# A change to a kernel

A Trainium2 kernel in raw Bass. Each change is traced through the code before it is run; then its result is given, and at the end why.

## The inputs

From the reference program:

~~~python
D_MODEL = 1024
BATCH = 1
SEQ = 512
DEPTH = 2
N_MEM = 256
BLOCK_Q = 128
MIX_WIDTH = D_MODEL
MEM_WIDTH = D_MODEL // 4
MAIN_WIDTH = MIX_WIDTH - MEM_WIDTH
MEM_HEADS = 4
MEM_DIM = MEM_WIDTH // MEM_HEADS
MLA_V = 64
MLA_HEADS = MAIN_WIDTH // MLA_V
MLA_NOPE = 64
MLA_ROPE = 32
MLA_QK = MLA_NOPE + MLA_ROPE
Q_LORA = 384
KV_LORA = 256
ROPE_THETA = 10000.0
MAX_POS_OFFSET = 4096
FOX_DIM = 64
FOX_HEADS = MAIN_WIDTH // FOX_DIM
EPS = 1e-6
N_A = (DEPTH + 1) // 2
N_B = DEPTH // 2
A_IN = Q_LORA + KV_LORA + MLA_ROPE + MEM_WIDTH + MIX_WIDTH
B_IN = 3 * MAIN_WIDTH + FOX_HEADS + MEM_WIDTH + MIX_WIDTH
CHUNK = 64
HGRN_BLOCK = 16
SB_BLOCK = 128
N_EVEN = (DEPTH + 1) // 2
N_ODD = DEPTH // 2
A_HEADS = 4
A_DK = 128
A_DV = 128
A_QK = A_HEADS * A_DK
A_V = A_HEADS * A_DV
B_HEADS = 4
B_HD = 128
B_WIDTH = B_HEADS * B_HD
P_EVEN = 2 * A_QK + 2 * A_V + 3 * B_WIDTH
MIX_EVEN = A_V + B_WIDTH
C_HEADS = 8
C_DQK = 64
C_DV = 128
C_QK = C_HEADS * C_DQK
C_V = C_HEADS * C_DV
def setup_inputs(seed=0):
    out = dict(first_inputs(seed))
    for name, value in second_inputs(seed + 1).items():
        if name != "x":
            out[name + "_2"] = value
    return out
def setup_inputs(seed=0):
    import zlib
    import numpy as np
    out = dict(_drawn_inputs(seed))
    spreads = {}
    factors = {'norm_pre': 2.839,
     'norm_post': 4.898,
     'mem_norm': 8.0,
     'q_norm_a': 6.825,
     'kv_norm_a': 4.431,
     'ada_b_2': 2.892,
     'norm_mix_g_2': 8.0,
     'norm_ffn_g_2': 8.0,
     'hgrn_norm_g_2': 8.0,
     'odd_conv_b_2': 64.0,
     'odd_norm_g_2': 64.0,
     'ffn_conv_b_2': 21.402,
     'final_g_2': 8.195,
     'odd_conv_w_2': 5.505}
    for name, (base, spread) in spreads.items():
        noise = np.random.default_rng([zlib.crc32(name.encode()), seed]).standard_normal(out[name].shape)
        drawn = base * np.exp(spread * noise) if base else spread * noise
        out[name] = jnp.asarray(drawn.astype(out[name].dtype))
    for name, factor in factors.items():
        out[name] = (out[name] * factor).astype(out[name].dtype)
    return out
~~~

## The kernel

This version passes the check below. Parts that the changes do not touch are left out, as marked.

~~~python
from contextlib import ExitStack
import numpy as np
import concourse.bass as bass
from concourse import mybir
P = 128
S = 512
NB = S // P
D = 1024
KT = D // P
M = 256
DEPTH = 2
EPS = 1e-6
# ... lines 13 to 16 left out
HD = 64
# ... lines 18 to 23 left out
GROUP = 32
RING = 3
SPLIT = 2
BY_GROUP = 5
CHUNK = 256
PIECES = 8
OUT_BY_ACT = ((0, 1, 2, 3), (0, 2))
ROT = 6
# ... lines 32 to 46 left out
VEC_ROWS = {}
for _tile, _names in enumerate([
# ... lines 49 to 55 left out
    for _n, _k in _names:
        VEC_ROWS[_n] = (_tile, _at, _k)
        _at += _k
# ... lines 59 to 65 stand in the diff
    _at += _k
C_ID, C_ONE, C_NINCL, C_NONE, C_CAUSAL, C_ROT, C_FREQ = 0, 128, 256, 384, 512, 640, 768
C_COLS = 769
HG_LEVELS = [1, 2, 4, 8, 16, 32, 64]
# ... lines 70 to 77 left out
    half = ROPE // 2
# ... lines 79 to 89 left out
    before = np.where(t <= s, -1e30, 0.0).astype(np.float32)
    return np.concatenate([c, m.reshape(P, -1), before], axis=1)
def weight_plan(a):
    def k8(name, w, lo, hi):
        v = w.rearrange("(t p) n -> p t n", p=P)
        return [(name, v[:, :, c:min(c + CHUNK, hi)], KT, min(CHUNK, hi - c)) for c in range(lo, hi, CHUNK)]
    plan = []
    ada = [("ada", c[1], KT, CHUNK) for l in range(DEPTH) for c in k8("ada", a["ada_w_2"][l], 0, 6 * D)]
    def add(chunks, behind=()):
        for n, c in enumerate(chunks):
# ... lines 100 to 112 stand in the diff
         ("q_nope", q[:, :, 6:HEADS, 0:NOPE], 3, (HEADS - 6) * NOPE)])
    kv = a["w_kv_up_a"][0].rearrange("(t p) (h n) -> p t h n", p=P, n=NOPE + HD)
    add([("kv_up", kv[:, :, :, 0:NOPE], 2, MAIN), ("kv_up", kv[:, :, :, NOPE:NOPE + HD], 2, MAIN)])
    add(k8("out_a", a["w_out"][0], 0, D), (0, 1, 1, 1))
    w = a["w_in_b"][0]
    gates = k8("in_b.gate", w, 2572, 3596)
# ... lines 119 to 123 left out
    for name, lo, behind in (("qa", 0, (0, 1)), ("fa", 512, (1, 1)), ("ia", 1024, (1, 1)), ("qb", 2048, ()), ("kb", 2560, ()),
                          ("vb", 3072, ()), ("ga", 1536, (1, 1))):
# ... lines 126 to 130 left out
        for lo, hi in FFN_PARTS:
# ... lines 132 to 148 left out
TURNED = 3
# ... lines 150 to 164 left out
        self.eng, self.seen = eng, {}
    def wait_ge(self, sem, value):
        if self.seen.get(sem.name, 0) < value:
            self.eng.wait_ge(sem, value)
            self.seen[sem.name] = value
class Chain:
    def __init__(self, eng, sem):
        self.eng, self.sem, self.n = eng, sem, 0
# ... lines 173 to 180 left out
def two_block_kernel(nc, a, out):
    plan = weight_plan(a)
    landing = []
    for n, (_, src, kt, _) in enumerate(plan):
        landing.append((landing[n - RING] if n >= RING else 0) + 16 * (kt if len(src.shape) == 4 else 1))
    with ExitStack() as ctx:
        def sb(name, shape, dt=F32):
            return ctx.enter_context(nc.sbuf_tensor(name, shape, dt))
        def sem(name):
            return ctx.enter_context(nc.semaphore(name))
        banks = [ctx.enter_context(nc.psum_tensor(f"bank{n}", [P, S], F32)) for n in range(8)]
        ssq_bank, mod_bank = banks[ROT], banks[ROT + 1]
        x = sb("x", [P, KT, S])
        ring = sb("ring", [P, RING, KT * CHUNK])
# ... lines 195 to 199 left out
        vecs = sb("vecs", [P, VEC_TILES * P])
# ... lines 201 to 204 left out
        sq = sb("sq", [P, 2, S])
# ... lines 206 to 216 left out
        wh = sb("wh", [P, SPLIT, KT * CHUNK], F32R)
        wl = sb("wl", [P, SPLIT, KT * CHUNK], F32R)
        slab = sb("slab", [P, 120 * 256])
        base = nc.sbuf_base - 120 * 1024
        def at(name, kb, *shape, dt=F32):
            return nc.alloc_sbuf_tensor_at(name, [P, *shape], dt, offset=base + int(kb * 1024))
        def pair(name, kh, kl, *shape):
            return at(name + "h", kh, *shape, dt=F32R), at(name + "l", kl, *shape, dt=F32R)
        ident = consts[:, C_ID:C_ID + P]
# ... lines 226 to 231 left out
        turned_sums = consts[:, C_CAUSAL:C_CAUSAL + 2 * SUMS]
        freq = consts[:, C_FREQ:C_FREQ + 1]
# ... lines 234 to 246 stand in the diff
        cqs, ckvs, kr = pair("cqs", 80, 86, 3, S), pair("ckvs", 92, 96, 2, S), at("kr", 100, S)
        rt, qr = at("rt", 48, 4, S), at("qr", 106, HEADS * ROPE // P, S)
# ... lines 249 to 251 left out
        qm = at("qm", 76, 2, S)
# ... lines 253 to 261 left out
        qb, kb, vb = (at(n, 48 + 8 * i, 4, S) for i, n in enumerate(("qb", "kb", "vb")))
# ... lines 263 to 290 left out
        maxima = nc.dram_tensor("maxima", (ML_HEADS, S), F32, kind="Internal").ap()
        out_n, out_tok = at("out_n", 0, KT, S), at("out_tok", 16, NB, D)
        def vec(name, n=0):
            tile, row, _ = VEC_ROWS[name]
            return vecs[:, tile * P + row + n:tile * P + row + n + 1]
        loaded_x, loaded_m, loaded_masks = sem("loaded_x"), sem("loaded_m"), sem("loaded_masks")
        loaded_c, loaded_p = sem("loaded_constants"), sem("loaded_positions")
        loaded_v = [sem("vectors_by_act"), sem("vectors_by_pool"), sem("vectors_by_sync")]
        landed = [sem(f"chunk_landed{n}") for n in range(RING)]
        filled = sem("banks_filled")
        emptied = {"act": sem("emptied_by_act"), "dve": sem("emptied_by_dve"),
                   "scores": sem("scores_emptied_by_act")}
        sq_ready, sq_used, sq_added = sem("square_ready"), sem("square_summed"), sem("square_pair_added")
        ssq_taken, var_ready, rstd_ready = sem("ssq_taken"), sem("inverse_ready"), sem("rstd_ready")
        wh_ready, wl_ready, w_part = sem("weights_high_part"), sem("weights_low_part"), sem("chunk_part_used")
        wh_half, halved = sem("weights_high_first_half"), []
        xh_ready, xl_ready, scaled = sem("high_part"), sem("low_part"), sem("normed")
        x_added = sem("x_tile_added")
        ada_done, ada_summed, ada_kept = sem("ada_partial"), sem("ada_summed"), sem("ada_pair_kept")
# ... lines 310 to 331 left out
        first_spread = sem("first_gate_maxima_spread")
        qk_conv, qk_silu, qk_pads, pads = sem("qk_conv"), sem("qk_ready"), sem("qk_pads"), sem("conv_pads")
# ... lines 334 to 340 stand in the diff
        released, tile_chunk, mark = [], [], {}
        def wait_emptied(eng, key):
            _, owner, nth, _ = tiles[index[key]]
            eng.wait_ge(emptied[owner], nth + 1)
        def load_vectors(eng, queue):
            for name, (tile, row, k) in list(VEC_ROWS.items())[queue::3]:
                base, _, l = name.partition("/")
# ... lines 348 to 351 left out
                eng.dma_start(vec_tok[row:row + k, tile, :], src.rearrange("(r p) -> r p", p=P)).then_inc(
# ... lines 353 to 355 left out
        def _(eng):
            pe = Engine(eng)
            owned = {"act": 0, "dve": 0, "scores": 0}
            counts = {"spread": 0, "sq": 0, "sq_sum": 0, "ada": 0, "sum": 0, "hn": 0, "part": 0}
            def free(n):
                _, who, nth, _ = tiles[n]
                if who in emptied:
                    pe.wait_ge(emptied[who], nth + 1)
                else:
                    pe.wait_ge(*who)
            def bank(key, owner):
                if len(rotation) >= ROT:
                    free(rotation[-ROT])
                rotation.append(len(tiles))
                return opened(key, owner, banks[(len(rotation) - 1) % ROT])
# ... lines 371 to 377 left out
            def warm(count, aside=False, n=S):
                if not count:
                    return
                if aside:
                    pe.wait_ge(ssq_taken, counts["hn"])
                elif len(rotation) >= ROT:
                    free(rotation[-ROT])
                b = ssq_bank if aside else banks[len(rotation) % ROT]
                for _ in range(count):
                    eng.matmul(b[:, 0:n], ident, consts[:, 0:n], start=True, stop=True)
# ... lines 388 to 400 left out
            def done(ins):
                ins.then_inc(filled, 1)
            def chunk(stage):
                n = len(chunks)
                name, _, kt, cols = plan[n]
                assert name == stage, (name, stage)
                chunks.append("pe")
                while len(chunks) < len(plan) and plan[len(chunks)][0] == "ada":
                    chunks.append("ada")
                    counts["ada"] += 1
                m = len(released)
                released.append(None)
                pe.wait_ge(wl_ready, m + 1)
                return m, [v[:, m % SPLIT, 0:kt * cols].rearrange("p (t n) -> p t n", t=kt) for v in (wh, wl)]
            def chunk_done(m, part=None):
                released[m] = (filled, len(tiles)) if part is None else (w_part, part)
            def ada_sums(lag):
                while counts["sum"] + 2 <= counts["ada"] - lag:
                    j = counts["sum"]
                    pe.wait_ge(ada_done, j + 2)
                    if j:
                        pe.wait_ge(ada_kept, j // 2)
                    for n in range(2):
                        src = acc[:, (j + n) % ACC, :].rearrange("p (h g c) -> p g h c", h=2, g=NB)
                        for g in range(NB):
                            mm = eng.matmul(mod_bank[g * GROUP:(g + 1) * GROUP, SUMS * n:SUMS * (n + 1)], ones[:, 0:GROUP],
                                            src[:, g], start=True, stop=True, skip_group_check=True)
                    mm.then_inc(ada_summed, 2)
                    counts["sum"] += 2
            def three(o, ws, cols, xs, k, toks, first, last, swap=False):
                for i, (a_, b_) in enumerate(((0, 0), (0, 1), (1, 0))):
                    w, xx = ws[a_][:, k, cols], xs[b_][:, k, toks]
                    l_, r_ = (xx, w) if swap else (w, xx)
                    mm = eng.matmul(o, l_, r_, start=(first and i == 0), stop=(last and i == 2))
                return mm
            def features(key, owner, ws, cols, xs, kts, ready, n=S):
                b = bank(key, owner)
                for k in range(kts):
                    pe.wait_ge(xl_ready, SPLIT_AT[ready] + k + 1)
                    mm = three(b[0:cols.stop - cols.start, 0:n], ws, cols, xs, k, slice(0, n), k == 0, k == kts - 1)
                done(mm)
            def tokens(key, owner, ws, cols, xs, kts, blk, ready):
                b = bank(key, owner)
                pe.wait_ge(xl_ready, SPLIT_AT[ready] + kts)
                for k in range(kts):
                    mm = three(b[:, 0:cols.stop - cols.start], ws, cols, xs, k, slice(blk * P, (blk + 1) * P),
                               k == 0, k == kts - 1, swap=True)
                done(mm)
            def group_sums(src, groups, first, last):
                for g in groups:
                    mm = eng.matmul(ssq_bank[g * GROUP:(g + 1) * GROUP, 0:P], ones[:, 0:GROUP], src[:, g * P:(g + 1) * P],
                                    start=first, stop=last, skip_group_check=True)
                return mm
            def norm_spread(last_use, groups=NB):
# ... lines 455 to 457 left out
                rows = groups * GROUP
# ... lines 459 to 472 left out
            def ssq(t, total):
                i = counts["sq"]
                pe.wait_ge(sq_ready, i + 1)
                if t == 0:
                    pe.wait_ge(ssq_taken, counts["hn"])
                    counts["hn"] += 1
                group_sums(sq[:, i % 2, :], range(NB), t == 0, t == total - 1).then_inc(sq_used, 1)
                counts["sq"] += 1
            def ssq_summed():
# ... lines 482 to 485 left out
                pe.wait_ge(sq_added, counts["sq_sum"])
                group_sums(sq_sum, range(NB), True, False).then_inc(sq_used, 1)
                for t in (KT - 2, KT - 1):
                    ssq(t, KT)
            def wide(keys, owner, ws, xs, kts, ready, n=S, behind=None):
                bs = [bank(key, owner) for key in keys]
                for k in range(kts):
                    pe.wait_ge(xl_ready, SPLIT_AT[ready] + k + 1)
                    for t, b in enumerate(bs):
                        mm = three(b[:, 0:n], ws, slice(t * P, (t + 1) * P), xs, k, slice(0, n), k == 0, k == kts - 1)
                        if k == kts - 1:
                            done(mm)
                    if behind is not None:
                        behind(k)
            def project(stage, nchunks, owner, ready, xs, tok=False, lag=None, fill=0, t=0):
                warm(fill)
                for _ in range(nchunks):
                    m, ws = chunk(stage)
                    cols = ws[0].shape[2]
# ... lines 505 to 508 left out
                    elif cols == CHUNK:
                        wide([(stage, t), (stage, t + 1)], owner, ws, xs, KT, ready)
                        t += 2
                    else:
                        features((stage, t), owner, ws, slice(0, cols), xs, KT, ready)
                    chunk_done(m)
# ... lines 515 to 535 stand in the diff
                for n in range(VEC_TILES):
# ... lines 537 to 608 stand in the diff
            norm_spread((cq_normed, 5))
            ada_sums(1)
            b = bank(("krot",), "dve")
            wait_emptied(pe, ("kr",))
            done(eng.matmul(b[ropes, :], rot, kr[ropes, :], start=True, stop=True))
            project("in_a.gate", 4, "act", "x_a", xa, lag=1)
# ... lines 615 to 638 left out
            def last_values():
                value_tiles(v_tiles[5:])
                chunk_done(m)
            value_tiles(v_tiles[:5])
            mark["att0"] = len(released)
            def attention(l, projected_last):
# ... lines 645 to 651 stand in the diff
                            kd, n, at_col = (NOPE + ROPE, HD + 2)[l], keys(h, i), column(h, i)
                            first, last = i == blocks[0], i == blocks[-1]
# ... lines 654 to 656 left out
                            else:
                                g_ = h - HEADS
                                rows = slice(HD * (g_ % 2), HD * (g_ % 2) + HD)
# ... lines 660 to 954 left out
            def out_second(stage, parts, xs, ready, last, between=None):
                for c in range(4):
# ... lines 957 to 960 left out
                    else:
                        bs = [bank(stage + (2 * c + t,), "dve") for t in range(2)]
# ... lines 963 to 1026 left out
            def ml_weights(pair):
                for j in range(3):
                    bs = [bank(("qk", 2 * pair + n, j), "dve") for n in range(2)]
                    for i in range(j, NB):
                        nb, c0 = TRI_BANK[i]
                        if nb == j:
                            for n, b in enumerate(bs):
                                rows = slice(64 * n, 64 * n + 64)
# ... lines 1035 to 1101 left out
            for half in range(2):
                for j in range(NB):
                    b = bank(("out", j, half), "act" if j in OUT_BY_ACT[half] else "dve")
                    pe.wait_ge(out_normed, KT // 2 * (half + 1))
                    for k in range(4):
# ... lines 1107 to 1112 stand in the diff
            return columns.rearrange("p (j r) -> p j r", r=GROUP)[:, :, 0:heads]
        def take(eng, key, owner):
            n = index[key]
            assert tiles[n][1] == owner
            eng.wait_ge(filled, n + 1)
            return tiles[n][3]
        def peek(eng, key):
            n = index[key]
            eng.wait_ge(filled, n + 1)
            return tiles[n][3]
        def transposed(eng, who, l, h, owner):
            for g in (0, 1) if owner == "act" else (2,):
# ... lines 1125 to 1127 left out
                for i in BLOCKS[g]:
# ... lines 1129 to 1131 left out
                    rows = probsT[:, h % TURNED, (i - skip) * P:(i - skip) * P + nk * turned(h)]
                    dst = rows.rearrange("p (j n) -> p j n", j=nk)[:, :, skip * P:(skip + 1) * P]
                    ins = eng.activation(dst, src, ACT.Copy) if owner == "act" else eng.tensor_copy(dst, src)
                ins.then_inc(emptied[owner], 1)
        @block.sync
# ... lines 1137 to 1150 stand in the diff
                        eng.dma_start(dst[:, t, :].rearrange("p (h n) -> p h n", h=src.shape[2]), src[:, t]
                                      ).then_inc(landed[n % RING], 16)
                    continue
                eng.dma_start(dst, src).then_inc(landed[n % RING], 16)
            for half in range(2):
                for j in range(NB):
                    wait_emptied(sp, ("out", j, half))
                    cols = slice(half * S, (half + 1) * S)
                    eng.dma_start(out[0, j * P:(j + 1) * P, cols], out_tok[:, j, cols]).then_inc(stored, 16)
            eng.wait_ge(stored, 16 * 2 * NB)
        @block.scalar
        def _(eng):
            act = Engine(eng)
# ... lines 1164 to 1170 stand in the diff
            eng.dma_start(pos_i[:, :], a["positions"][0].partition_broadcast(P)).then_inc(loaded_p, 16)
            def split_weights(upto):
# ... lines 1173 to 1179 stand in the diff
                    eng.activation(wh[:, m % SPLIT, h:w], ring[:, n % RING, h:w], ACT.Copy).then_inc(wh_ready, 1)
                    used["w"] += 1
            def split_half(m):
                n = pe_at[m]
                act.wait_ge(*released[m - SPLIT])
                act.wait_ge(landed[n % RING], landing[n])
                h = plan[n][2] * plan[n][3] // 2
                eng.activation(wh[:, m % SPLIT, 0:h], ring[:, n % RING, 0:h], ACT.Copy).then_inc(wh_half, 1)
                halved.append(m)
            def empty(key, out, func=ACT.Copy, part=None, owner="act", **kw):
                split_weights(tile_chunk[index[key]] + 2)
                b = take(act, key, owner)
                eng.activation(out, b[:, :] if part is None else b[part], func, **kw).then_inc(emptied[owner], 1)
            def high(src, dst, sem_in=None, value=0):
                if sem_in is not None:
                    act.wait_ge(sem_in, value)
                eng.activation(dst, src, ACT.Copy).then_inc(xh_ready, 1)
            def high_normed(tmp, dst, ts=range(KT)):
                for t in ts:
                    used["n"] += 1
                    high(tmp[:, t % 2, :], dst[0][:, t, :], scaled, used["n"])
            def square(src, t=None):
# ... lines 1202 to 1204 left out
                eng.activation(sq[:, i % 2, :], src, ACT.Square).then_inc(sq_ready, 1)
# ... lines 1206 to 1212 left out
            def root(rows=P):
                k = used["norm"]
                act.wait_ge(var_ready, k + 1)
                v = var[0:rows, k % 2, :] if k == BY_GROUP else roots[0:rows, k % 2, :]
                eng.activation(v, v, ACT.Sqrt).then_inc(rstd_ready, 1)
                used["norm"] += 1
            def load_roots():
                chain.link(eng.activation(early[:, :], ones[:, 0:1], ACT.Sqrt))
            def load_exponentials():
# ... lines 1222 to 1259 stand in the diff
            for t in range(5):
# ... lines 1261 to 1281 stand in the diff
            for t in range(3):
                high(cq[:, t, :], cqs[0][:, t, :], cq_normed, t + 1)
            for t in range(2):
                high(ckv[:, t, :], ckvs[0][:, t, :], cq_normed, 3 + t + 1)
            eng.activation(cs[:, :], vecs[:, 0:KT], ACT.Silu).then_inc(cs_ready, 1)
# ... lines 1287 to 1291 left out
            for name, dst in (("q", qf), ("k", kf)):
                for h in range(0, HEADS, 2):
# ... lines 1294 to 1296 left out
                    eng.activation(dst[0:NOPE, h + 1, :], b[NOPE:P, :], ACT.Copy).then_inc(emptied["act"], 1)
# ... lines 1298 to 1383 left out
            half_bank = (slice(0, P), slice(0, CHUNK))
# ... lines 1385 to 1608 left out
        def _(eng):
# ... lines 1610 to 1621 left out
            def ada_steps(count):
                for _ in range(count):
# ... lines 1624 to 1631 left out
                    for k in range(1, KT):
                        ins = eng.scalar_tensor_tensor(out=s, in0=w[:, k, :], scalar=cs[:, k:k + 1], in1=s,
# ... lines 1634 to 1639 left out
            def add_squares(pair):
                i = used["squares"]
                dve.wait_ge(sq_ready, i + 2)
                if pair == 0:
                    ins = eng.tensor_tensor(sq_sum[:, :], sq[:, i % 2, :], sq[:, (i + 1) % 2, :], ALU.add)
                else:
                    dve.wait_ge(sq_added, used["pairs"])
                    chain.link(eng.tensor_tensor(sq_sum[:, :], sq_sum[:, :], sq[:, i % 2, :], ALU.add))
                    ins = eng.tensor_tensor(sq_sum[:, :], sq_sum[:, :], sq[:, (i + 1) % 2, :], ALU.add)
# ... lines 1649 to 1651 left out
            def inverse(count, width, groups=NB, squares=None):
# ... lines 1653 to 1658 left out
                rows = slice(0, groups * GROUP)
# ... lines 1660 to 1672 left out
            def root_of(k):
                return peek(dve, ("rs", k))
            def scale_by(k, src, dst, gains, ready, n=S):
                rs = root_of(k)
# ... lines 1677 to 1682 left out
            def low(src, dst, shift=None):
                used["x"] += 1
                dve.wait_ge(xh_ready, used["x"])
                hi, lo = dst
                hi = hi.bitcast(F32)
                if shift is None:
                    eng.tensor_tensor(lo, src, hi, ALU.subtract).then_inc(xl_ready, 1)
                else:
                    eng.scalar_tensor_tensor(out=lo, in0=src, scalar=shift, in1=hi, op0=ALU.add, op1=ALU.subtract
                                             ).then_inc(xl_ready, 1)
# ... lines 1693 to 1695 left out
            def normed_split(gains, tmp, dst, shifts=None, summed=False):
# ... lines 1697 to 1700 left out
                rs = root_of(used["norm"] - 1)
                def tail(t):
                    low(tmp[:, t % 2, :], (dst[0][:, t, :], dst[1][:, t, :]), None if shifts is None else shifts[t])
                for t, g in enumerate(gains):
                    if t >= 2:
                        dve.wait_ge(xl_ready, used["x"])
                    eng.scalar_tensor_tensor(out=tmp[:, t % 2, :], in0=x[:, t, :], scalar=g, in1=rs[:, :],
                                             op0=ALU.mult, op1=ALU.mult).then_inc(scaled, 1)
                    if t >= 1:
                        tail(t - 1)
                tail(KT - 1)
# ... lines 1712 to 1742 stand in the diff
            sr, cr = sin[:, :], cos[:, :]
            chain.link(eng.tensor_copy(pr, pos_i[:, :]))
# ... lines 1745 to 1747 left out
            chain.link(eng.tensor_scalar(tr, tr, magic, None, ALU.subtract))
# ... lines 1749 to 1755 left out
            chain.link(eng.tensor_scalar(cr, sr, float(np.pi / 2), None, ALU.add))
            chain.link(eng.tensor_scalar(tr, cr, float(np.pi), 2 * float(np.pi), ALU.is_gt, ALU.mult))
# ... lines 1758 to 1763 stand in the diff
            eng.tensor_copy(identb[:, :], ident).then_inc(const_ready, 1)
            eng.tensor_copy(causal[:, :], consts[:, C_CAUSAL:C_CAUSAL + P]).then_inc(const_ready, 1)
            inverse(3, Q_LORA)
            inverse(2, KV_LORA)
            scale_by(2, cq, cq, [vec("q_norm_a", t) for t in range(3)], cq_normed)
            scale_by(3, ckv, ckv, [vec("kv_norm_a", t) for t in range(2)], cq_normed)
# ... lines 1770 to 1775 left out
            def turned_parts(key, src, par, rows):
                b = take(dve, key, "dve")
                dve.wait_ge(sin_ready, 2)
                eng.tensor_tensor(rt[rows, par, :], b[rows, :], sin[rows, :], ALU.mult).then_inc(emptied["dve"], 1)
                chain.link(eng.tensor_tensor(rt[rows, 2 + par, :], src, cos[rows, :], ALU.mult))
                wait_emptied(dve, key)
            dve.wait_ge(xl_ready, used["x"])
            turned_parts(("krot",), kr[ropes, :], 1, ropes)
            eng.tensor_tensor(kr[ropes, :], rt[ropes, 1, :], rt[ropes, 3, :], ALU.add).then_inc(kr_ready, 1)
# ... lines 1785 to 1842 left out
            def out_first(l):
# ... lines 1844 to 1848 left out
                rs = root_of(used["norm"] - 1)
# ... lines 1850 to 1855 left out
                        eng.scalar_tensor_tensor(out=xb[1][:, t - 2, :], in0=x[:, t - 2, :], scalar=vec("norm_pre", KT + t - 2),
                                                 in1=xb[0][:, t - 2, :].bitcast(F32), op0=ALU.mult, op1=ALU.subtract
                                                 ).then_inc(xl_ready, 1)
# ... lines 1859 to 2002 left out
            def softplus(h):
# ... lines 2004 to 2006 left out
                for j in range(3):
# ... lines 2008 to 2011 left out
                    ins = eng.scalar_tensor_tensor(out=soft[:, c], in0=b[:, 0:n], scalar=0.0, in1=lnb[:, c],
# ... lines 2013 to 2088 left out
            for t in range(KT):
# ... lines 2090 to 2093 left out
                for k in range(1, 4):
                    ins = eng.scalar_tensor_tensor(out=u, in0=qk_raw[:, t, k:k + S], scalar=wcol(k, t), in1=u,
# ... lines 2096 to 2109 left out
            for pair in range(ML_HEADS // 2):
                dve.wait_ge(dec_masked, 2 * pair + 2)
                for j in range(3):
                    for h in (2 * pair, 2 * pair + 1):
# ... lines 2114 to 2117 left out
                        eng.scalar_tensor_tensor(out=W[:, c], in0=b[:, 0:n], scalar=64.0 ** -0.5, in1=W[:, c],
                                                 op0=ALU.mult, op1=ALU.mult).then_inc(emptied["dve"], 1)
            ds, rs = den_sq, head_rs
# ... lines 2121 to 2140 left out
            normed(3, D, x, out_n, [vec("final_g_2", t) for t in range(KT)], out_normed, squares=2)
            for half in range(2):
                for j in range(NB):
                    if j not in OUT_BY_ACT[half]:
                        empty(("out", j, half), out_tok[:, j, half * S:(half + 1) * S])
        @block.gpsimd
# ... lines 2147 to 2153 stand in the diff
                    n = pe_at[m]
                    w = plan[n][2] * plan[n][3]
                    h = w // 2 if m in halved else 0
                    if h:
                        pool.wait_ge(wh_half, halved.index(m) + 1)
                        eng.tensor_tensor(wl[:, m % SPLIT, 0:h], ring[:, n % RING, 0:h],
                                          wh[:, m % SPLIT, 0:h].bitcast(F32), ALU.subtract)
                    pool.wait_ge(wh_ready, m + 1)
                    eng.tensor_tensor(wl[:, m % SPLIT, h:w], ring[:, n % RING, h:w],
                                      wh[:, m % SPLIT, h:w].bitcast(F32), ALU.subtract).then_inc(wl_ready, 1)
# ... lines 2164 to 2166 left out
            wait_emptied(pool, ("xT", KT - 1))
            eng.dma_start(masks_f[:], a["const_f32"][:, C_COLS:]).then_inc(loaded_masks, 16)
# ... lines 2169 to 2173 left out
            def low_piece(m, i):
                n = pe_at[m]
                w = plan[n][2] * plan[n][3] // PIECES
                cols = slice(i * w, (i + 1) * w)
                pool.wait_ge(wh_ready, m + 1)
                ins = eng.tensor_tensor(wl[:, m % SPLIT, cols], ring[:, n % RING, cols],
# ... lines 2180 to 2287 left out
~~~

## The check

Each version is built for the chip and then run in the instruction-level simulator with its race detector on. The run must end, and the outputs must be finite and agree with the reference within bounds. A version can fail by a data race, a semaphore race, a deadlock, NaN or inf, wrong values, a read of memory that it has not written, or a refusal by the build. The simulator fills memory that was never written with NaN and refuses most reads of bytes that still belong to an earlier tile. The race detector takes semaphore waits and drains, with what follows from them, as order. Queue order serves between TensorE's matmuls and transposes, except in the row-tile case below; on another engine it does not order a compute instruction's write after an earlier compute instruction's read, whatever the distance. It also counts as data races, when nothing orders them, two engines on one PSUM bank and 32-partition quadrant, reads included; two matmuls from different row tiles of one tiling mode into one bank and quadrant; and two Pool instructions in which different Q7 cores both read or both write the same 16 partitions, the cores being counted from each operand's start partition. A wait on an engine's compute instruction covers its earlier compute instructions. Most reads of SBUF or PSUM bytes last written under another tensor's name are refused, padding included.

## Change 1, to the kernel above

~~~diff
--- before.py
+++ after.py
@@ -59,7 +59,7 @@
 VEC_TILES = 4
 SHARED = ((), (1, 3, 5))
 SPLIT_AT, _at = {}, 0
-for _n, _k in [("mem", 8), ("x_a", 8), ("cq", 3), ("ckv", 2), ("y_a", 8), ("x_b", 8), ("y_b", 8), ("x_even", 8),
+for _n, _k in [("x_a", 8), ("mem", 8), ("cq", 3), ("ckv", 2), ("y_a", 8), ("x_b", 8), ("y_b", 8), ("x_even", 8),
                ("y_even", 8), ("x_ffn0", 8), ("ffn0/0", 12), ("ffn0/1", 10), ("x_odd", 8), ("y_odd", 8),
                ("x_ffn1", 8), ("ffn1/0", 12), ("ffn1/1", 10)]:
     SPLIT_AT[_n] = _at
@@ -100,13 +100,12 @@
             plan.append(c)
             for _ in range(behind[n] if n < len(behind) else 0):
                 plan.append(ada.pop(0))
-    for l in range(DEPTH):
-        add(k8("mem.v", a["w_mem_kv"][l], M, 2 * M))
-    for l in reversed(range(DEPTH)):
-        add(k8("mem.k", a["w_mem_kv"][l], 0, M))
     w = a["w_in_a"][0]
-    add(k8("in_a.cq", w, 0, 256) + k8("in_a.cq", w, 256, 512) + k8("in_a.kr", w, 512, 672)
-        + k8("in_a.qm", w, 672, 928))
+    add(k8("in_a.cq", w, 0, 256) + k8("in_a.cq", w, 256, 512) + k8("in_a.kr", w, 512, 672))
+    for name, lo in (("mem.v", M), ("mem.k", 0)):
+        for l in range(DEPTH):
+            add(k8(name, a["w_mem_kv"][l], lo, lo + M))
+    add(k8("in_a.qm", w, 672, 928))
     add(k8("in_a.gate", w, 928, 1952))
     q = a["w_q_up_a"][0].rearrange("(t p) (h n) -> p t h n", p=P, n=NOPE + ROPE)
     add([("q_rope", q[:, :, :, NOPE:], 3, HEADS * ROPE), ("q_nope", q[:, :, 0:6, 0:NOPE], 3, 6 * NOPE),
@@ -234,13 +233,11 @@
         sq_sum = at("sq_sum", 110, S)
         km = at("km", 112, DEPTH, 2, M)
         vm = at("vm", 116, DEPTH, 2, M)
-        x_tok, m_tok, vec_tok = at("x_tok", 32, NB, D), at("m_tok", 48, 2, D), at("vec_tok", 56, VEC_TILES, P)
-        masks_f, ktok = at("masks_f", 40, (len(HG_LEVELS) + 2) * P), at("ktok", 32, 2, S)
-        kwl, kwh = (at(n, kb, DEPTH, KT * CHUNK, dt=F32R) for n, kb in (("kwl", 48), ("kwh", 64)))
-        mem_n = at("mem_n", 64, KT, M)
-        mh, ml = pair("mem", 80, 88, KT, M)
+        x_tok, m_tok, vec_tok = at("x_tok", 32, NB, D), at("m_tok", 88, 2, D), at("vec_tok", 56, VEC_TILES, P)
+        masks_f = at("masks_f", 40, (len(HG_LEVELS) + 2) * P)
+        mem_n = at("mem_n", 80, KT, M)
+        mh, ml = pair("mem", 64, 72, KT, M)
         xa = pair("xa", 0, 16, KT, S)
-        tmp_a = at("tmp_a", 106, 2, S)
         pos_i, posf, turn = at("pos_i", 96, S, dt=I32), at("posf", 98, S), at("turn", 100, S)
         cos, sin = at("cos", 102, S), at("sin", 104, S)
         cq, ckv = at("cq", 48, 3, S), at("ckv", 54, 2, S)
@@ -334,7 +331,6 @@
         f_scaled, silu_done, rs_kept = sem("forget_rows_biased"), sem("gate_silu"), sem("row_scales_kept")
         x_shared = sem("residual_added_by_pool")
         post_scaled, mem_normed, cq_normed = sem("post_scaled"), sem("mem_normed"), sem("cq_normed")
-        mem_high, mem_low = sem("memory_weights_high"), sem("memory_weights_low")
         conv_ready, gelu_ready = sem("conv_ready"), sem("gelu_ready")
         stored, out_normed = sem("stored"), sem("out_normed")
         tiles, index, chunks, rotation = [], {}, [], []
@@ -515,21 +511,6 @@
                     if lag is not None:
                         ada_sums(lag)
             pe.wait_ge(loaded_c, 16)
-            pe.wait_ge(loaded_m, 16)
-            def joint(name, ws, b, ks):
-                o = name[:, :].rearrange("p (l n) -> p l n", l=DEPTH)
-                for k in ks:
-                    pe.wait_ge(xl_ready, SPLIT_AT["mem"] + k + 1)
-                    mm = three(o, ws, slice(None), (mh, ml), k, slice(b * P, (b + 1) * P), k == 0, k == KT - 1, swap=True)
-                return mm
-            def both(w):
-                return w[:, :, :].rearrange("p l (t n) -> p t l n", t=KT)
-            for k in range(0, KT, 2):
-                b = bank(("mT", k), "dve")
-                for j in range(4):
-                    t = eng.transpose(b[:, j * P:(j + 1) * P],
-                                      m_tok[:, j % 2, (k + j // 2) * P:(k + j // 2 + 1) * P], ident)
-                done(t)
             def turn_vectors():
                 for queue in range(3):
                     pe.wait_ge(loaded_v[queue], 16 * len(list(VEC_ROWS)[queue::3]))
@@ -537,72 +518,69 @@
                     rows = max(r + k for t, r, k in VEC_ROWS.values() if t == n)
                     b = bank(("vec", n), "dve")
                     done(eng.transpose(b[:, 0:rows], vec_tok[0:rows, n, :], ident[0:rows, 0:rows]))
-            for k in range(4):
-                if k == 2:
-                    turn_vectors()
-                i = counts["sq"]
-                pe.wait_ge(sq_ready, i + 1)
-                group_sums(sq[:, i % 2, 0:M], range(2), k == 0, False)
-                group_sums(sq[:, i % 2, M:2 * M], range(2), False, k == 3).then_inc(sq_used, 1)
-                counts["sq"] += 1
-            counts["hn"] += 1
-            warm(2, n=S // 2)
-            norm_spread((mem_normed, KT), 2)
-            warm(7, n=S // 2)
-            for _ in range(2 * DEPTH):
-                chunks.append("mem")
-            bs = [bank(("vm", b), "act") for b in range(2)]
-            pe.wait_ge(mem_low, DEPTH)
+            def turn_memory():
+                pe.wait_ge(loaded_m, 16)
+                for k in range(0, KT, 2):
+                    b = bank(("mT", k), "dve")
+                    for j in range(4):
+                        t = eng.transpose(b[:, j * P:(j + 1) * P],
+                                          m_tok[:, j % 2, (k + j // 2) * P:(k + j // 2 + 1) * P], ident)
+                    done(t)
+            def sum_memory():
+                pe.wait_ge(ssq_taken, counts["hn"])
+                for k in range(4):
+                    i = counts["sq"]
+                    pe.wait_ge(sq_ready, i + 1)
+                    group_sums(sq[:, i % 2, 0:M], range(2), k == 0, False)
+                    group_sums(sq[:, i % 2, M:2 * M], range(2), False, k == 3).then_inc(sq_used, 1)
+                    counts["sq"] += 1
+                counts["hn"] += 1
             for k in range(KT):
-                for b in range(2):
-                    mm = joint(bs[b], (both(wh), both(wl)), b, (k,))
-                    if k == KT - 1:
-                        done(mm)
-            mark["mem.v"] = len(tiles)
-            pe.wait_ge(loaded_x, 16)
-            for k in range(KT):
+                pe.wait_ge(loaded_x, 16 * (1 + k // 4))
                 b = bank(("xT", k), "dve")
                 for j in range(NB):
                     t = eng.transpose(b[:, j * P:(j + 1) * P], x_tok[:, j, k * P:(k + 1) * P], ident)
                 done(t)
+                if k == 3:
+                    turn_vectors()
                 if k >= 2:
                     ssq(k - 2, KT)
             for k in range(KT - 2, KT):
                 ssq(k, KT)
-            pe.wait_ge(mem_low, 2 * DEPTH)
-            for b in range(2):
-                done(joint(bank(("ktok", b), "act"), (both(kwh), both(kwl)), b, range(KT)))
-                if b == 0:
-                    norm_spread((scaled, KT))
-            def turn_keys():
-                for l in range(DEPTH):
-                    kb_ = bank(("kT", l), "act")
-                    for b in range(2):
-                        wait_emptied(pe, ("ktok", b))
-                    for c in range(2):
-                        for b in range(2):
-                            t = eng.transpose(kb_[:, (2 * c + b) * P:(2 * c + b + 1) * P],
-                                              ktok[:, b, (2 * l + c) * P:(2 * l + c + 1) * P], ident)
-                    done(t)
-            for c in range(2):
-                m, ws = chunk("in_a.cq")
-                wide([("cq", 2 * c + t) for t in range(2)], "act", ws, xa, KT, "x_a")
-                chunk_done(m)
-                if c == 0:
-                    turn_keys()
-                ada_sums(1)
+            warm(2, n=S // 2)
+            norm_spread((scaled, KT))
+            warm(3, n=S // 2)
+            m, ws = chunk("in_a.cq")
+            wide([("cq", t) for t in range(2)], "act", ws, xa, KT, "x_a")
+            chunk_done(m)
+            turn_memory()
+            m, ws = chunk("in_a.cq")
+            features(("cq", 2), "act", ws, slice(0, P), xa, KT, "x_a")
+            sum_memory()
+            features(("cq", 3), "act", ws, slice(P, 2 * P), xa, KT, "x_a")
+            chunk_done(m)
             m, ws = chunk("in_a.kr")
             features(("cq", 4), "act", ws, slice(0, P), xa, KT, "x_a")
-            for t in range(2):
-                ssq(t, 3)
+            norm_spread((mem_normed, KT), 2)
             features(("kr",), "act", ws, slice(P - NOPE, P + ROPE), xa, KT, "x_a")
             chunk_done(m)
-            ssq(2, 3)
-            ada_sums(1)
+            for l in range(DEPTH):
+                m, ws = chunk("mem.v")
+                for b in range(2):
+                    tokens(("vm", l, b), "act", ws, slice(0, M), (mh, ml), KT, b, "mem")
+                chunk_done(m)
+                for t in ((0, 1), (2,))[l]:
+                    ssq(t, 3)
+            for l in range(DEPTH):
+                m, ws = chunk("mem.k")
+                for t in range(2):
+                    features(("km", l, t), "act", ws, slice(t * P, (t + 1) * P), (mh, ml), KT, "mem", n=M)
+                chunk_done(m)
+                if l == 0:
+                    for t in range(2):
+                        ssq(t, 2)
             m, ws = chunk("in_a.qm")
             features(("in_a.qm", 0), "act", ws, slice(0, P), xa, KT, "x_a")
-            for t in range(2):
-                ssq(t, 2)
             norm_spread((cq_normed, 3))
             features(("in_a.qm", 1), "act", ws, slice(P, 2 * P), xa, KT, "x_a")
             chunk_done(m)
@@ -645,7 +623,7 @@
                 def scores(h):
                     if h == HEADS:
                         wait_emptied(pe, (("in_a.qm", "in_b.qm")[l], 1))
-                        wait_emptied(pe, ("kT", DEPTH - 1))
+                        wait_emptied(pe, ("km", DEPTH - 1, 1))
                     for g, blocks in enumerate(BLOCKS):
                         b = bank(("s", l, h, g), "act")
                         for i in blocks:
@@ -1107,6 +1085,8 @@
                         t = eng.transpose(b[:, k * P:(k + 1) * P], out_n[:, 4 * half + k, j * P:(j + 1) * P], ident)
                     done(t)
             assert len(chunks) == len(plan)
+        def xa_tmp(t):
+            return (mod_bank, ssq_bank)[t % 2][:, :]
         def odd_y_of(h):
             return og[:, h, :] if h < 2 else tiles[index[("yb", h)]][3][:, :]
         def heads_of(columns, heads):
@@ -1137,14 +1117,16 @@
         def _(eng):
             sp = Engine(eng)
             eng.dma_start(consts[:, :], a["const_f32"][:, 0:C_COLS]).then_inc(loaded_c, 16)
-            eng.dma_start(m_tok[:], a["mem"][0].rearrange("(b p) d -> p b d", p=P)).then_inc(loaded_m, 16)
+            for half in range(2):
+                cols = slice(half * S, (half + 1) * S)
+                eng.dma_start(x_tok[:, :, cols], a["x"][0][:, cols].rearrange("(b p) d -> p b d", p=P)).then_inc(loaded_x, 16)
             load_vectors(eng, 2)
             for n, (name, src, kt, cols) in enumerate(plan):
-                if n == DEPTH:
-                    eng.dma_start(x_tok[:], a["x"][0].rearrange("(b p) d -> p b d", p=P)).then_inc(loaded_x, 16)
+                if n == 2:
+                    eng.dma_start(m_tok[:], a["mem"][0].rearrange("(b p) d -> p b d", p=P)).then_inc(loaded_m, 16)
                 if n >= RING:
                     user = chunks[n - RING]
-                    sp.wait_ge({"pe": wl_ready, "ada": ada_done, "mem": mem_low}[user], chunks[:n - RING + 1].count(user))
+                    sp.wait_ge({"pe": wl_ready, "ada": ada_done}[user], chunks[:n - RING + 1].count(user))
                 dst = ring[:, n % RING, 0:kt * cols].rearrange("p (t n) -> p t n", t=kt)
                 if len(src.shape) == 4:
                     for t in range(kt):
@@ -1164,7 +1146,7 @@
             chain = Chain(eng, act_step)
             used = {"sq": 0, "norm": 0, "w": 0, "n": 0, "added": 0, "summed": 0}
             sq_free = []
-            pe_at = [n for n, c in enumerate(plan) if c[0] not in ("ada", "mem.v", "mem.k")]
+            pe_at = [n for n, c in enumerate(plan) if c[0] != "ada"]
             load_vectors(eng, 0)
             eng.dma_start(bf[0:HEADS, 0:1], a["b_f"].rearrange("a h -> h a")).then_inc(loaded_p, 16)
             eng.dma_start(bf[0:16, 1:2], a["odd_gate_b_2"].rearrange("a h -> h a")).then_inc(loaded_p, 16)
@@ -1173,7 +1155,8 @@
                 while used["w"] < min(upto, len(released)):
                     m = used["w"]
                     n = pe_at[m]
-                    act.wait_ge(*(released[m - SPLIT] if m >= SPLIT else (filled, mark["mem.v"])))
+                    if m >= SPLIT:
+                        act.wait_ge(*released[m - SPLIT])
                     act.wait_ge(landed[n % RING], landing[n])
                     w = plan[n][2] * plan[n][3]
                     h = w // 2 if m in halved else 0
@@ -1222,38 +1205,20 @@
                 chain.link(eng.activation(early[:, :], ones[:, 0:1], ACT.Exp))
             act.wait_ge(loaded_c, 16)
             load_roots()
-            def split_memory(n, dst):
-                act.wait_ge(landed[n % RING], landing[n])
-                eng.activation(dst, ring[:, n % RING, :], ACT.Copy).then_inc(mem_high, 1)
             def square_memory(k):
                 wait_emptied(act, ("mT", 2 * k))
                 square(mem_n[:, 2 * k:2 * k + 2, :])
-            def empty_memory(key, out):
-                b = take(act, key, "act")
-                eng.activation(out, b[:, :].rearrange("p (l n) -> p l n", l=DEPTH), ACT.Copy).then_inc(emptied["act"], 1)
-            for k in range(4):
-                square_memory(k)
-            split_memory(0, wh[:, 0, :])
-            root(2 * GROUP)
-            split_memory(1, wh[:, 1, :])
-            for t in range(KT):
-                high(mem_n[:, t, :], mh[:, t, :], mem_normed, t + 1)
-            split_memory(2, kwh[:, 1, :])
-            act.wait_ge(xl_ready, SPLIT_AT["mem"] + KT)
-            split_memory(3, kwh[:, 0, :])
-            for b in range(2):
-                empty_memory(("vm", b), vm[:, :, b, :])
             for k in range(KT):
                 wait_emptied(act, ("xT", k))
                 square(x[:, k, :])
                 if k == 3:
                     split_weights(1)
-            split_weights(2)
             root()
-            empty_memory(("ktok", 0), ktok[:, 0, :].rearrange("p (l n) -> p l n", l=DEPTH))
-            high_normed(tmp_a, xa, range(4))
-            empty_memory(("ktok", 1), ktok[:, 1, :].rearrange("p (l n) -> p l n", l=DEPTH))
-            high_normed(tmp_a, xa, range(4, KT))
+            for t in range(KT):
+                used["n"] += 1
+                high(xa_tmp(t), xa[0][:, t, :], scaled, used["n"])
+                if t == 1:
+                    split_weights(2)
             def square_lora(t):
                 wait_emptied(act, ("cq", t))
                 square(cq[:, t, :] if t < 3 else ckv[:, t - 3, :])
@@ -1261,21 +1226,32 @@
                 dst = cq[:, t, :] if t < 3 else ckv[:, t - 3, :]
                 empty(("cq", t), dst)
                 if t == 1:
-                    for l in range(DEPTH):
-                        empty(("kT", l), km[:, l, :, :].rearrange("p c m -> p (c m)"))
+                    for k in range(4):
+                        square_memory(k)
+                if t == 2:
+                    root(2 * GROUP)
+                if t == 3:
                     act.wait_ge(angle_ready, 1)
                     eng.activation(sin[:, :], sin[:, :], ACT.Sin).then_inc(sin_ready, 1)
                     eng.activation(cos[:, :], cos[:, :], ACT.Sin).then_inc(sin_ready, 1)
                     load_roots()
-                if t == 2:
-                    for u in range(2):
-                        square_lora(u)
-            for t in range(2, 4):
+            for t in range(KT):
+                high(mem_n[:, t, :], mh[:, t, :], mem_normed, t + 1)
+            for t in range(2):
                 square_lora(t)
             empty(("kr",), kr[ropes, :], part=(ropes, slice(0, S)))
-            square_lora(4)
+            half_bank = (slice(0, P), slice(0, M))
+            for l in range(DEPTH):
+                for b in range(2):
+                    empty(("vm", l, b), vm[:, l, b, :], part=half_bank)
+                for t in ((2,), (3, 4))[l]:
+                    square_lora(t)
+            for l in range(DEPTH):
+                for t in range(2):
+                    empty(("km", l, t), km[:, l, t, :], part=half_bank)
+                if l == 0:
+                    root()
             split_weights(tile_chunk[index[("in_a.qm", 0)]] + 2)
-            root()
             root()
             for t in range(2):
                 empty(("in_a.qm", t), qm[:, t, :])
@@ -1712,31 +1688,25 @@
             def empty(key, out, part=None):
                 b = take(dve, key, "dve")
                 eng.tensor_copy(out, b[:, :] if part is None else b[part]).then_inc(emptied["dve"], 1)
-            for k in range(0, KT, 2):
-                empty(("mT", k), mem_n[:, k:k + 2, :].rearrange("p k m -> p (k m)"))
-            for n in range(VEC_TILES):
-                rows = max(r + k for t, r, k in VEC_ROWS.values() if t == n)
-                empty(("vec", n), vecs[:, n * P:n * P + rows], (slice(0, P), slice(0, rows)))
+            for k in range(KT):
+                empty(("xT", k), x[:, k, :])
+                if k == 3:
+                    for n in range(VEC_TILES):
+                        rows = max(r + k_ for t, r, k_ in VEC_ROWS.values() if t == n)
+                        empty(("vec", n), vecs[:, n * P:n * P + rows], (slice(0, P), slice(0, rows)))
             wait_emptied(dve, ("vec", VEC_TILES - 1))
-            def low_memory(n, hi, lo):
-                dve.wait_ge(mem_high, n + 1)
-                eng.tensor_tensor(lo, ring[:, n % RING, :], hi.bitcast(F32), ALU.subtract).then_inc(mem_low, 1)
-            inverse(4, D, 2)
-            low_memory(0, wh[:, 0, :], wl[:, 0, :])
+            inverse(KT, D)
             rs = root_of(used["norm"] - 1)
             for t in range(KT + 1):
                 if t < KT:
-                    eng.scalar_tensor_tensor(out=mem_n[:, t, :], in0=mem_n[:, t, :], scalar=vec("mem_norm", t),
-                                             in1=rs[:, 0:M], op0=ALU.mult, op1=ALU.mult).then_inc(mem_normed, 1)
-                if t == 1:
-                    low_memory(1, wh[:, 1, :], wl[:, 1, :])
+                    if t >= 2:
+                        dve.wait_ge(xl_ready, used["x"])
+                    eng.scalar_tensor_tensor(out=xa_tmp(t), in0=x[:, t, :], scalar=vec("norm_pre", t), in1=rs[:, :],
+                                             op0=ALU.mult, op1=ALU.mult).then_inc(scaled, 1)
                 if t >= 1:
-                    low(mem_n[:, t - 1, :], (mh[:, t - 1, :], ml[:, t - 1, :]))
-            low_memory(2, kwh[:, 1, :], kwl[:, 1, :])
-            low_memory(3, kwh[:, 0, :], kwl[:, 0, :])
-            for k in range(KT):
-                empty(("xT", k), x[:, k, :])
-            normed_split([vec("norm_pre", t) for t in range(KT)], tmp_a, xa)
+                    low(xa_tmp(t - 1), (xa[0][:, t - 1, :], xa[1][:, t - 1, :]))
+            for k in range(0, KT, 2):
+                empty(("mT", k), mem_n[:, k:k + 2, :].rearrange("p k m -> p (k m)"))
             dve.wait_ge(loaded_p, 48)
             pr = posf[:, :]
             tr = turn[:, :]
@@ -1758,6 +1728,14 @@
             chain.link(eng.tensor_tensor(cr, cr, tr, ALU.subtract))
             eng.tensor_scalar(cr, cr, lim, -lim, ALU.min, ALU.max)
             eng.tensor_scalar(sr, sr, lim, -lim, ALU.min, ALU.max).then_inc(angle_ready, 1)
+            inverse(4, D, 2)
+            rs = root_of(used["norm"] - 1)
+            for t in range(KT + 1):
+                if t < KT:
+                    eng.scalar_tensor_tensor(out=mem_n[:, t, :], in0=mem_n[:, t, :], scalar=vec("mem_norm", t),
+                                             in1=rs[:, 0:M], op0=ALU.mult, op1=ALU.mult).then_inc(mem_normed, 1)
+                if t >= 1:
+                    low(mem_n[:, t - 1, :], (mh[:, t - 1, :], ml[:, t - 1, :]))
             dve.wait_ge(loaded_masks, 16)
             eng.tensor_copy(masks[:, :], masks_f[:, 0:(len(HG_LEVELS) + 1) * P]).then_inc(const_ready, 1)
             eng.tensor_copy(not_before[:, :], masks_f[:, (len(HG_LEVELS) + 1) * P:]).then_inc(const_ready, 1)
@@ -2147,7 +2125,7 @@
         def _(eng):
             pool = Engine(eng)
             low_done = [0]
-            pe_at = [n for n, c in enumerate(plan) if c[0] not in ("ada", "mem.v", "mem.k")]
+            pe_at = [n for n, c in enumerate(plan) if c[0] != "ada"]
             def low_weights(upto):
                 while low_done[0] < min(upto, len(released)):
                     m = low_done[0]
~~~

### Trace

1. Hunks in order.
 - `SPLIT_AT`: x_a becomes 0, mem 8; cq stays 16.
 - Plan: cq, cq, kr, mem.v×2, mem.k×2, qm; the memory chunks become ordinary "pe" chunks.
 - Slab: m_tok to 88, mem_n to 80, mh/ml to 64/72; ktok, kwl, kwh and tmp_a go.
 - Semaphores: mem_high and mem_low go.
 - PE: x is turned first; memory transposes and sums sit among the cq tiles; vm and km are direct projections.
 - Scores wait on ("km", 1, 1) instead of kT.
 - `xa_tmp`: alternates mod_bank (7) and ssq_bank (6).
 - SP: x arrives as two column-half DMAs, both on loaded_x; m_tok is issued at n == 2.
 - ACT, DVE: reordered to match, with `pe_at` and `split_weights` changed.
 - Pool: `pe_at`.

2. Split counters. DVE calls `low` eight times for xa, then eight for mem, and ACT's `high` calls follow the same order. A wait for "x_a" reaches 8, and for "mem" 16. The cq group begins at 16. The numbers agree.

3. Plan against `chunk`. M = 256 = CHUNK, so each memory matrix is one chunk. The plan is cq(0), cq(1), kr(2), mem.v(3,4), mem.k(5,6), qm(7), and the PE calls `chunk` in that order, so the name assert holds. `add` puts no ada chunk there, so a removed `ada_sums(1)` had `counts["ada"]` = 0 and did nothing. For n = 3, SP waits `wl_ready` 1; Pool's subtraction of chunk 0 supplies it. For m < 2, `split_weights` needs no release, because nothing else now writes wh first. This place closes.

4. Slab bytes. mem_n takes 8 KiB (80-88), m_tok 88-96, mh 64-72, ml 72-80. cqs (80-92) lands on mem_n and m_tok. Could ACT's write of cqs meet its own earlier read of mem_n? DVE's memory `low` waits for that `xh_ready`, its reads precede the `cq_normed` increment, and ACT's `high(cq...)` waits `cq_normed`. The order is carried by semaphores. m_tok was read by the transposes, whose fills DVE takes through the mT tiles. qm (76-80) covers ml, but its tile is filled after the last km matmul. turn (100-102) is replaced by kr only after ACT's `angle_ready` wait. No hole here.

5. PSUM temporaries. DVE writes `xa_tmp(t)` in fp32, legal for PSUM by the Trainium skill's PSUM page. Its in1 `rs` is a bank and in0 is SBUF x, so there is one PSUM input; `low` also has one. At t = 2 the wait is `xl_ready` 1: low 0 is complete, and it waited for high 0. At t = 7 it is 6, covering low 5 and high 5 on the same bank. Meanwhile ACT can be reading only the other bank. Does the PE reuse bank 6 too early? `sum_memory` comes after `features(("cq", 2)...)`, which reached `xl_ready` 8. That covers every use.

6. Norm order. x is root 0, memory root 1, q and kv are 2 and 3; the `scale_by(2` and `scale_by(3` arguments remain right. ACT calls `root` for x, `root(2 * GROUP)`, one after km l = 0 and one after split_weights, matching four `inverse` calls. Squares: 8 for x, 4 for memory, then 5 lora; PE consumes 8, 4, 3, 2 in that order. ACT's fourth memory square can need the PE's sums, which lie behind cq tile 2; its bank (rotation index 19) frees index 13, cq0, already emptied by ACT. No cycle is visible. Bodies of `inverse` and `norm_spread` are partly left out.

7. vm and km. `tokens` and `features(..., n=M)` write columns 0:256, and `half_bank` reads exactly those. The replacement score wait names the last km tile, and ACT's empties are in order, so it covers all of them.

8. The x load. SP issues, in one loop with no wait between trips, `eng.dma_start(x_tok[:, :, cols], ...).then_inc(loaded_x, 16)` for half 0 (columns 0:512) and half 1 (512:1024). The PE waits `pe.wait_ge(loaded_x, 16 * (1 + k // 4))`: 16 for k = 0..3, 32 for k = 4..7. For k = 0 the transposes read x_tok columns 0:128, all in half 0. Does the value 16 show that half 0 landed?

9. The Trainium skill's DMA page says that a completion is up to 16 separate increments by engines that finish independently, and that two DMAs in flight on one semaphore can fill each other's count: a wait for the first 16 can pass before the first DMA has fully landed. Say half 0 has posted 12 and half 1 has posted 4. The semaphore reads 16, and four engines' shares of x_tok columns 0:512 are still missing. Both DMAs being on SP does not help, since that page gives no FIFO completion per issuing engine. Nothing else orders the reader: `loaded_c` concerns consts.

10. Other shared DMA semaphores, for comparison of counts. `loaded_p` is waited at 48 for its three DMAs. `loaded_v[queue]` is waited at 16 times its whole list. `stored` is waited at 16 * 2 * NB, its total. `landed[n % RING]` has a next DMA only after `wl_ready` or `ada_done` of the earlier chunk, and a 4-D chunk is waited at its whole sum. Those waits need every outstanding increment. Only `loaded_x` at 16 can be met by a mixture, for k = 0..3; the wait at 32 is sound.

11. Weighing. The layout, bank reuse, counters and rotation hold on the printed lines. The wait at 16 is met by increments of either of two unordered DMAs on every build, irrespective of which bytes arrive, and it stands at the PE's first x transpose. It would also leave x_tok's reads unordered with half 0, but the semaphore itself is the first cause. The expected report is a semaphore race on loaded_x.

Verdict before the run: it fails with a semaphore race (chance of passing: 6 in 100).

### Result

The version failed with a semaphore race.

~~~text
SemaphoreRace: PE (I-152) waits for semaphore $100 loaded_x >= 16, which can be met by SP (I-10119) (incremented it to 16) and also by SP (I-10120) (incremented it to 32): on hardware the wait may pass after either.
~~~

## Trying a fix

Step 9 found this fault: in the message, SP I-10119 and I-10120 are the two half loads, and PE I-152 waits for `loaded_x` at 16. A repair must give each half its own count; two semaphores keep the PE's early start on half 0.

~~~diff
--- before.py
+++ after.py
@@ -291,5 +291,6 @@
             tile, row, _ = VEC_ROWS[name]
             return vecs[:, tile * P + row + n:tile * P + row + n + 1]
-        loaded_x, loaded_m, loaded_masks = sem("loaded_x"), sem("loaded_m"), sem("loaded_masks")
+        loaded_x = [sem(f"loaded_x{n}") for n in range(2)]
+        loaded_m, loaded_masks = sem("loaded_m"), sem("loaded_masks")
         loaded_c, loaded_p = sem("loaded_constants"), sem("loaded_positions")
         loaded_v = [sem("vectors_by_act"), sem("vectors_by_pool"), sem("vectors_by_sync")]
@@ -537,5 +538,5 @@
                 counts["hn"] += 1
             for k in range(KT):
-                pe.wait_ge(loaded_x, 16 * (1 + k // 4))
+                pe.wait_ge(loaded_x[k // 4], 16)
                 b = bank(("xT", k), "dve")
                 for j in range(NB):
@@ -1120,5 +1121,5 @@
             for half in range(2):
                 cols = slice(half * S, (half + 1) * S)
-                eng.dma_start(x_tok[:, :, cols], a["x"][0][:, cols].rearrange("(b p) d -> p b d", p=P)).then_inc(loaded_x, 16)
+                eng.dma_start(x_tok[:, :, cols], a["x"][0][:, cols].rearrange("(b p) d -> p b d", p=P)).then_inc(loaded_x[half], 16)
             load_vectors(eng, 2)
             for n, (name, src, kt, cols) in enumerate(plan):
~~~

Each semaphore now receives one DMA's 16 increments, so a wait at 16 can be met only by the half that the transposes read: k = 0..3 by half 0, k = 4..7 by half 1. One more semaphore is used out of the 256 on the core, of which some are reserved. A left-out use of `loaded_x` would break the build, and a second fault in the reordered norms or bank reuse could now show; the printed lines suggest neither. Chance of passing: 82 in 100.

The patched version passed the check.

The run confirms that separate semaphores cure the race: each wait at 16 on `loaded_x[k // 4]` counts one DMA's increments alone. The patched version was not run on a chip. The two loads may still overlap, no part of the change is given up and no further order is added. Waiting for 32 before k = 0 would also serve, at the cost of the start on half 0 alone, so the words before the patch that a repair must give each half its own count are too strict.

## Why change 1 failed

The rule that decides the case is in the Trainium skill's DMA page: a DMA's 16 increments come from engines that finish independently, so with two DMAs in flight on one semaphore, 16 does not say whose increments they are. The page reports stale partitions from this on trn2.

Before the change, one DMA loaded all of `x_tok`, and the PE waited for its whole 16, so nothing else could meet that wait.

The trace in hindsight. Steps 8 to 10 decided it, and they hold: they set the two unordered DMAs against the wait at 16, and cleared the wait at 32 and the other shared DMA semaphores that step 10 lists. The result answers the question that ends step 8. The patched version differs from the failing one only in this semaphore, and its passing bears out the conclusions of steps 4 to 7 in the simulator alone. Step 6 rested partly on left-out bodies of `inverse` and `norm_spread`, and said so.

To carry over. When several DMAs share one semaphore, check for each wait short of their full total that every DMA it does not count is issued only after that wait, or after the counted DMAs have completed. Otherwise give them separate semaphores or wait for the full total; issuing from one queue does not make the count say which DMA has landed.
